# A change to a kernel

A Trainium2 kernel in Tile. Each change is traced through the code before it is run; then its result is given, and at the end why.

## The inputs

From the reference program:

~~~python
D_MODEL = 1024
BATCH = 1
SEQ = 1024
DEPTH = 1
PLE_DIM = 256
D_RG = D_MODEL // 2
RG_BLOCKS = 8
RG_BLOCK = D_RG // RG_BLOCKS
CONV_WIDTH = 4
RG_C = 8.0
D_HG = D_MODEL // 2
HG_HEAD_DIM = 128
HG_HEADS = D_HG // HG_HEAD_DIM
HG_CHUNK = 64
D_MIX = D_RG + D_HG
D_IN = 2 * D_RG + 4 * D_HG
EPS = 1e-6
DEPTH_2 = 2
CHUNK = 64
Q_BLOCK = 128
N_A = DEPTH_2 // 2
N_B = DEPTH_2 - N_A
ALPHA = (2.0 * DEPTH_2) ** 0.25
BETA = (8.0 * DEPTH_2) ** -0.25
A_HEAD_DIM = 64
A_HEADS = D_MODEL // A_HEAD_DIM
LORA_W = 64
LORA_A = 64
LORA_G = 128
GN_EPS = 64e-5
B_HEAD_DIM = 64
B_HEADS = D_MODEL // (2 * B_HEAD_DIM)
SUBLN_EPS = 1e-5
REL_BUCKETS = 32
REL_MAX_DIST = 128
D_FF = 4 * D_MODEL
LN_EPS = 1e-5
_drawn_inputs = setup_inputs
def setup_inputs(seed=0):
    out = dict(first_inputs(seed))
    for name, value in second_inputs(seed + 1).items():
        if name != "x":
            out[name + "_2"] = value
    return out
def setup_inputs(seed=0):
    import zlib
    import numpy as np
    out = dict(_drawn_inputs(seed))
    spreads = {}
    factors = {'rg_ba': 8.0,
     'rg_bx': 7.06,
     'hg_lb': 8.0,
     'ple_norm_w': 3.186,
     'b_ple_gate': 3.121,
     'a_w1_2': 8.0,
     'a_w2_2': 8.0,
     'a_a0_2': 7.095,
     'a_k_k_2': 6.255,
     'a_k_a_2': 5.414,
     'a_lnx_g_2': 5.913,
     'a_lnx_b_2': 8.0,
     'b_subln_g_2': 5.21}
    for name, (base, spread) in spreads.items():
        noise = np.random.default_rng([zlib.crc32(name.encode()), seed]).standard_normal(out[name].shape)
        drawn = base * np.exp(spread * noise) if base else spread * noise
        out[name] = __import__('jax').numpy.asarray(drawn.astype(out[name].dtype))
    for name, factor in factors.items():
        out[name] = (out[name] * factor).astype(out[name].dtype)
    return out
~~~

## The kernel

This version passes the check below. Parts that the changes do not touch are left out, as marked.

~~~python
import math
from contextlib import ExitStack
import concourse.bass as bass
from concourse import mybir
F32 = mybir.dt.float32
F32R = mybir.dt.float32r
I32 = mybir.dt.int32
AF = mybir.ActivationFunctionType
ALU = mybir.AluOpType
AX = mybir.AxisListType
PSUM = bass.MemoryType.PSUM
DRAM = bass.MemoryType.DRAM
P = 128
T = 1024
D = 1024
H2 = 512
NT = T // P
NK = D // P
# ... lines 19 to 28 left out
def half(h):
    return slice(h * H2, h * H2 + H2)
# ... lines 31 to 33 left out
    def tile(self, shape, dtype, tag, **kw):
        return self.pools.get(tag, self.pools.get(None)).tile(shape, dtype, tag=tag, **kw)
class Ring:
    def __init__(self, a, na, b, nb):
        self.a, self.na, self.b, self.n, self.at = a, na, b, na + nb, {}
    def tile(self, shape, dtype, tag, **kw):
        if tag == "wr":
            return self.a.tile(shape, dtype, tag=tag, **kw)
        i = self.at.get(tag, 0)
        self.at[tag] = i + 1
        return (self.a if i % self.n < self.na else self.b).tile(shape, dtype, tag=tag, **kw)
class Net:
    def __init__(self, tc, t, ctx):
        self.tc, self.nc, self.t, self.ctx = tc, tc.nc, t, ctx
# ... lines 48 to 50 left out
    def pool(self, ctx, name, bufs, side="left", space=None):
        kw = {} if space is None else {"space": space}
        if space is not DRAM:
            kw["reuse_waits"] = "tile"
        if space is None:
            kw["side"] = side
        return ctx.enter_context(self.tc.tile_pool(name=name, bufs=bufs, **kw))
# ... lines 58 to 83 left out
        hi = wp.tile([P, nk, n], F32R, tag="wh", name="wh")
# ... lines 85 to 90 left out
                raw = wp.tile([P, kk, width], F32, tag="wr", name="wr", bufs=self.wraw)
# ... lines 92 to 111 left out
            ps = pp.tile([P, 512], F32, tag="ax", name="psT", bufs=self.axb)
# ... lines 113 to 293 left out
            pr = pp.tile([P, 512], F32, tag="ax", name="pr")
            nc.tensor.matmul(out=pr, lhsT=self.gw["rg_wa"][:, j], rhs=y, start=True, stop=True)
            pi = pp.tile([P, 512], F32, tag="ax", name="pi")
# ... lines 297 to 368 left out
            pv = pp.tile([P, 512], F32, tag="ax", name="pv")
# ... lines 370 to 390 left out
            pk = pp.tile([P, 512], F32, tag="ax", name="pk")
# ... lines 392 to 395 left out
            psc = pp.tile([P, 512], F32, tag="ax", name="psc")
# ... lines 397 to 403 left out
            pds = [pp.tile([P, 512], F32, tag="ax", name="pd") for b in range(2)]
# ... lines 405 to 417 left out
            po = pp.tile([P, 512], F32, tag="ax", name="po")
# ... lines 419 to 437 left out
            py = pp.tile([P, 512], F32, tag="ax", name="py")
# ... lines 439 to 457 left out
            pt = ep.tile([P, 2, T], F32, name="pt")
            for m in range(NT):
                pm = wk.tile([P, 256], F32, tag="pm", name="pm", bufs=1)
                nc.sync.dma_start(out=pm, in_=t["p"][0, 0, m * P : m * P + P, :])
                ps = pp.tile([P, 512], F32, tag="ax", name="psp")
                for i in range(2):
                    self.transp(ps[:, cols(i)], pm[:, cols(i)])
                nc.scalar.copy(out=pt[:, :, cols(m)], in_=ps[:, :256].rearrange("p (a b) -> p a b", a=2))
            def act(k):
                return yh[:, k, cols(m)], yl[:, k, cols(m)]
            for q in range(4):
                c = slice(256 * q, 256 * q + 256)
                wh, wl = self.unit(wp, t["w_out"][0], 0, NK, [256 * q], 256)
                for m in range(NT):
                    ps = pp.tile([P, 512], F32, tag="mm", name="psm")[:, :256]
                    self.mm3(ps, act, lambda k: (wh[:, k], wl[:, k]), range(NK))
                    self.tt(X[m][:, c], X[m][:, c], ps, ALU.add)
                    if q < 3:
                        continue
                    hn = self.rms(wk, X[m], nw)
                    def put(g, ps, m=m):
                        self.split(yh[:, 4 * g : 4 * g + 4, cols(m)], yl[:, 4 * g : 4 * g + 4, cols(m)], ps)
                    self.tok_to_feat(pp, hn, put)
            fw = xhi.tile([P, D], F32, tag="nw", name="fw")
            nc.sync.dma_start(out=fw, in_=t["final_norm_w"].partition_broadcast(P))
            for q in range(4):
                c = slice(256 * q, 256 * q + 256)
                wh, wl = self.unit(wp, t["w_ple_gate"][0], 0, NK, [256 * q], 256)
                wpl = wk.tile([P, 2, 256], F32, tag="wpl", name="wpl")
                nc.sync.dma_start(out=wpl, in_=t["w_ple_proj"][0][:, c].rearrange("(k p) f -> p k f", p=P))
                bg = wk.tile([P, 256], F32, tag="pm", name="bg", bufs=1)
                nc.sync.dma_start(out=bg, in_=t["b_ple_gate"][0][c].partition_broadcast(P))
                for m in range(NT):
                    bank = pp.tile([P, 512], F32, tag="mm", name="psg")
                    ps, pq = bank[:, :256], bank[:, 256:]
                    self.mm3(ps, act, lambda k: (wh[:, k], wl[:, k]), range(NK))
                    for k in range(2):
                        nc.tensor.matmul(
                            out=pq, lhsT=pt[:, k, cols(m)], rhs=wpl[:, k], start=False, stop=k == 1, skip_group_check=True
                        )
                    g = wk.tile([P, 256], F32, tag="g", name="g")
                    self.tt(g, ps, bg, ALU.add)
                    self.act(g, g, AF.Sigmoid)
                    self.tt(g, pq, g, ALU.mult)
                    self.tt(X[m][:, c], X[m][:, c], g, ALU.add)
                    if q < 3:
                        continue
                    x1 = self.rms(wk, X[m], fw, X[m])
                    nc.sync.dma_start(out=x1d[m * P : m * P + P, :], in_=x1)
                    self.to_xf(pp, x1, xf, m)
        self.wcols = 1024
    def to_xf(self, pp, x1, xf, m):
        def put(g, ps):
            o = 1 + m % 4 * P
            self.nc.scalar.copy(out=xf[m // 4][:, 4 * g : 4 * g + 4, o : o + P], in_=ps)
            if m == 3:
                self.nc.scalar.copy(out=xf[1][:, 4 * g : 4 * g + 4, 0:1], in_=ps[:, :, P - 1 : P])
        self.tok_to_feat(pp, x1, put)
    def rms(self, wk, x, w, out=None):
        r = wk.tile([P, D], F32, tag="rms", name="rmsx", bufs=2)
        out = r if out is None else out
        ss = wk.tile([P, 1], F32, tag="ss", name="ss")
        self.act(r, x, AF.Square, accum_out=ss)
        self.ts(ss, ss, 1.0 / D, ALU.mult, EPS, ALU.add)
        rs = self.rsqrt(wk, ss, 1)
        self.stt(out, x, rs, w, ALU.mult, ALU.mult)
        return out
    def alloc3(self, ctx):
        p = self.pool(ctx, "c3", 1, side="right")
        self.sgh = p.tile([P, T], F32R, name="sgh")
        self.sgl = p.tile([P, T], F32R, name="sgl")
        self.pc = p.tile([P, NK, 16], F32, name="pc")
        self.bonus = p.tile([P, NT, 16], F32, name="bonus")
    def sigmoid(self, out, in_, bias=None):
        if bias is None:
            self.act(out, in_, AF.Tanh, scale=0.5)
        else:
            self.act(out, in_, AF.Tanh, scale=0.5, bias=bias)
        self.act(out, out, AF.Copy, scale=0.5, bias=0.5)
    def stage3a(self, cx, xf, abd, vd, wkv):
        nc, t = self.nc, self.t
        with ExitStack() as ctx:
            self.wraw = 2
# ... lines 541 to 547 stand in the diff
            pp = Tagged({k: self.pool(ctx, f"ps3{k}", 4, space=PSUM) for k in ("ax", None)})
            mu = self.vec["a_mu_2"]
            cst = {}
            mu1 = lp.tile([P, 6 * NK], F32, name="mu1")
            self.ts(mu1, mu, -1.0, ALU.mult, 1.0, ALU.add)
            def consts():
                cst["rk"] = rk = lp.tile([P, NK, 2], F32, name="selrk")
                for f in range(NK):
                    self.ts(rk[:, f], self.sel2, self.vec["a_r_k_2"][:, f : f + 1], ALU.mult)
                cst["hv"] = hv = lp.tile([P, 4, NK], F32, name="hv")
                self.ts(hv[:, 0], self.vec["a_w0_2"], 0.5, ALU.mult)
                self.ts(hv[:, 1], self.vec["a_a0_2"], 0.5, ALU.mult)
                self.ts(hv[:, 2], self.vec["a_k_a_2"], 0.5, ALU.mult)
                self.ts(hv[:, 3], self.vec["a_k_a_2"], -0.5, ALU.mult, 1.0, ALU.add)
                cst["b48"] = b48 = lp.tile([48, NK, P], F32R, name="b48")
                raw = wp.tile([P, D], F32, tag="wr", name="lraw", bufs=2)[:48]
                nc.sync.dma_start(out=raw, in_=t["c_b48"])
                nc.scalar.copy(out=b48, in_=raw.rearrange("h (f p) -> h f p", p=P))
                cst["w2"] = []
                for b, nm in enumerate(("a_w2_2", "a_a2_2")):
                    raw = wp.tile([P, D], F32, tag="wr", name="lraw", bufs=2)
                    for r in range(2):
                        nc.sync.dma_start(out=raw[64 * r : 64 * r + 64], in_=t[nm][0])
                    w = lp.tile([P, D], F32R, name=f"w2{b}")
                    l = slice(64 - 64 * b, 128 - 64 * b)
                    nc.scalar.copy(out=w, in_=raw)
                    self.tt(w[l], raw[l], w[l].bitcast(F32), ALU.subtract)
# ... lines 575 to 581 stand in the diff
                    m = mp.tile([P, 2, H2], F32R, tag="lm", name="lm")
                    mh, ml = m[:, 0], m[:, 1]
                else:
                    mh, ml = (mpe.tile([P, H2], F32R, tag=tag + n, name=tag + n) for n in "hl")
                self.split(mh, ml, x)
                return mh, ml
            def lora_w(nm, n):
                raw = wp.tile([P, NK, n], F32, tag="wr", name="lraw", bufs=2)
                nc.sync.dma_start(out=raw, in_=t[nm][0].rearrange("(k p) f -> p k f", p=P))
                wh = wp.tile([P, NK, P], F32R, tag="lwh", name="lwh", bufs=1)
                wl = wp.tile([P, NK, P], F32R, tag="lwl", name="lwl", bufs=1)
                if n == P:
                    self.split(wh, wl, raw)
                else:
                    h, l = (w.rearrange("p k (r f) -> p k r f", f=n) for w in (wh, wl))
                    self.split(h, l, raw.unsqueeze(2).to_broadcast([P, NK, P // n, n]))
                return wh, wl
            def lora1(ps, w, i, h, k, first, last):
                mx = mix1(i, k, h, "lm")
                self.mm3(ps, lambda _: (w[0][:, k], w[1][:, k]), lambda _: mx, range(1), first, last)
            def steps_mix(i, h, dst):
                return [lambda k=k: dst.append(mix1(i, k, h, "m")) for k in range(NK)]
            def phase(c):
                if c == "v":
                    return [("a_w_v_2", 2 * q * P, 2, 512 * nh, 512) for nh in range(2) for q in range(4)]
                return [(f"a_w_{c}_2", 0, NK, f * P, P) for f in range(NK)]
            units = [u for c in "vkrkvr" for u in phase(c)]
            loaded = []
            def unit(ahead=1):
                while units and len(loaded) <= ahead:
                    nm, r0, nk, c, n = units.pop(0)
                    loaded.append(self.unit(wp, t[nm][0], r0, nk, [c], n))
                return loaded.pop(0)
            def steps_v(h, xv):
                t0 = h * H2
                st = {}
                def step(nh, q):
                    if q == 0:
                        st["ps"] = [pp.tile([P, 512], F32, tag="ax", name="psv") for _ in range(4)]
                    ps = st["ps"]
                    wh, wl = unit()
                    for m in range(4):
                        self.mm3(
                            ps[m],
                            lambda k: (xv[2 * q + k][0][:, cols(m)], xv[2 * q + k][1][:, cols(m)]),
                            lambda k: (wh[:, k], wl[:, k]), range(2), q == 0, q == 3,
                        )
                        if q == 3:
                            v = wk.tile([P, 512], F32, tag="wk", name="v")
                            v3 = v.rearrange("p (b j n) -> p b j n", b=2, n=64)
                            nc.scalar.copy(out=v3, in_=ps[m].rearrange("p (j b n) -> p b j n", b=2, n=64))
                            nc.sync.dma_start(
                                out=vd[t0 + m * P : t0 + m * P + P, :, 256 * nh : 256 * nh + 256],
                                in_=v.rearrange("p (b x) -> p b x", b=2),
                            )
                return [lambda nh=nh, q=q: step(nh, q) for nh in range(2) for q in range(4)]
            def dense(x):
                wh, wl = unit()
                p = pp.tile([P, 512], F32, tag="mm", name="psrk", bufs=3)
                self.mm3(p, lambda k: (wh[:, k], wl[:, k]), lambda k: x[k], range(NK))
                return p
            def steps_k(xk, ks, n16):
                st = {}
                def step(f):
                    if f == 0:
                        st["pn"] = pp.tile([P, 512], F32, tag="lo", name="pn", bufs=1)[:48]
                    pn = st["pn"]
                    p = dense(xk)
                    kr = kp.tile([P, 512], F32, tag="kr", name="kr")
                    nc.scalar.copy(out=kr, in_=p)
                    sq = wk.tile([P, 512], F32, tag="wk", name="sq")
                    self.act(sq, p, AF.Square, scale=self.vec["a_k_k_2"][:, f : f + 1])
                    w = self.heads[:, 14 - 2 * f : 62 - 2 * f]
                    nc.tensor.matmul(out=pn, lhsT=w, rhs=sq, start=f == 0, stop=f == NK - 1)
                    ks.append(kr)
                    if f == NK - 1:
                        s, y, a = (wk.tile([P, 512], F32, tag="wk", name=n)[:48] for n in ("s16", "y16", "a16"))
                        self.ts(s, pn, 1e-24, ALU.max)
                        self.newton(y, a, s)
                        yr = lp.tile([48, 512], F32R, tag="n16", name="n16")
                        nc.scalar.copy(out=yr, in_=y)
                        self.tt(yr[32:48], y[32:48], yr[32:48].bitcast(F32), ALU.subtract)
                        n16.append(yr)
                return [lambda f=f: step(f) for f in range(NK)]
            def steps_wa(h, out):
                st = {}
                def step(i, k):
                    if k == 0:
                        st["ps"] = pp.tile([P, 512], F32, tag="lo", name="psl", bufs=1)
                        st["w"] = lora_w(("a_w1_2", "a_a1_2")[i], 64)
                    ps = st["ps"]
                    lora1(ps, st["w"], (1, 4)[i], h, k, k == 0, k == NK - 1)
                    if k == NK - 1:
                        x = wk.tile([P, H2], F32, tag="wk", name="sx")
                        self.act(x, ps, (AF.Tanh, AF.Copy)[i])
                        xh = lp.tile([P, H2], F32R, tag=f"th{i}", name="th")
                        if i == 0:
                            out.append(lp.tile([P, H2], F32R, tag="tl", name="tl"))
                        out.append(xh)
                        r = slice(64 * i, 64 * i + 64)
                        nc.scalar.copy(out=xh, in_=x)
                        self.tt(out[0][r], x[r], xh[r].bitcast(F32), ALU.subtract)
                return [lambda i=i, k=k: step(i, k) for i in range(2) for k in range(NK)]
            def steps_g(h):
                st = {}
                def step(k):
                    if k == 0:
                        st["ps"] = pp.tile([P, 512], F32, tag="lo", name="psl", bufs=1)
                        st["w"] = lora_w("a_g1_2", 128)
                    lora1(st["ps"], st["w"], 5, h, k, k == 0, k == NK - 1)
                    if k == NK - 1:
                        g = wk.tile([P, H2], F32, tag="wk", name="g")
                        self.sigmoid(g, st["ps"])
                        self.split(self.sgh[:, half(h)], self.sgl[:, half(h)], g)
                return [lambda k=k: step(k) for k in range(NK)]
            def steps_r(h, xr, ks, n16, la):
                tail = []
                def step(f):
# ... lines 700 to 710 stand in the diff
                        for z in sd[len(sd) * i // len(main) : len(sd) * (i + 1) // len(main)]:
                            z()
                    s()
            def solves(q):
                kw = {"tag": "mm", "bufs": 3} if q else {"tag": "ax"}
                s = w.solve(q, lambda name: pp.tile([P, 512], F32, name=name, **kw))
                if q:
                    w.rest, s["subs"], s["finish"] = s["subs"][0:] + s["finish"], s["subs"][:0], []
                return s["scores"] + s["start"] + s["subs"] + s["finish"]
            xs = {"k": [], "v": []}
            loaded.append(None)
            unit()
            weave(steps_mix(3, 0, xs["v"]))
            ks, n16, la, xr = [], [], [], []
            weave(steps_v(0, xs["v"]), steps_mix(2, 0, xs["k"]), steps_wa(0, la))
            consts()
            weave(steps_k(xs["k"], ks, n16), steps_mix(0, 0, xr), steps_g(0))
            cx.close()
            w = wkv()
            xs = {"k": [], "v": []}
            mixes = steps_mix(2, 1, xs["k"])
            weave(steps_r(0, xr, ks, n16, la), mixes[:3])
            for z in mixes[3:]:
                z()
            ks, n16, la, xr = [], [], [], []
            weave(steps_k(xs["k"], ks, n16), steps_mix(3, 1, xs["v"]), steps_g(1), solves(0))
            weave(steps_v(1, xs["v"]), steps_mix(0, 1, xr), steps_wa(1, la), [lambda: None] * 0 + solves(1))
            weave(steps_r(1, xr, ks, n16, la))
        return w
    def newton(self, y, a, x):
        self.ts(y.bitcast(I32), x.bitcast(I32), -0.5, ALU.mult, MAGIC, ALU.add)
        for _ in range(3):
            self.tt(a, x, y, ALU.mult)
            self.stt(a, a, -0.5, y, ALU.mult, ALU.mult)
            self.stt(y, a, 1.5, y, ALU.add, ALU.mult)
    def time_mix_pe(self, pp, f, n16, la, cst):
        nc = self.nc
        tl = la[0]
        ps = []
        for b in range(2):
            r = slice(64 * b, 64 * b + 64)
            w = cst["w2"][b]
            p = pp.tile([P, 512], F32, tag="ax", name="psl2")
            nc.tensor.matmul(out=p, lhsT=w[:, cols(f)], rhs=la[1 + b], start=True, stop=False)
            nc.tensor.matmul(out=p, lhsT=w[r, cols(f)], rhs=tl[r], start=False, stop=True)
            ps.append(p)
        pn = pp.tile([P, 512], F32, tag="ax", name="pnb")
        nc.tensor.matmul(out=pn, lhsT=cst["b48"][:, f], rhs=n16, start=True, stop=True)
        return ps[0], ps[1], pn
    def time_mix(self, wk, mp, f, h, pr, kr, ps, cst, abd):
        nc = self.nc
        pw, pa, pn = ps
        hv = cst["hv"]
        def tmp(name):
            return wk.tile([P, 512], F32, tag="wk", name=name)
        def v3(x):
            return x.rearrange("p (c n) -> p c n", n=64)
        fc = slice(f, f + 1)
        sg = tmp("sg")
        self.sigmoid(sg, pw, hv[:, 0, fc])
        ta = tmp("ta")
        self.act(ta, pa, AF.Tanh, scale=0.5, bias=hv[:, 1, fc])
        kk = tmp("kk")
        self.stt(kk, kr, self.vec["a_k_k_2"][:, fc], pn, ALU.mult, ALU.mult)
        cs = tmp("cs")
        art = wk.tile([P, 8, 2, 64], F32, tag="ab", name="art", bufs=2)
        bkt = mp.tile([P, 2, H2], F32R, tag="lm", name="bkt").bitcast(F32)
        bkt = bkt.rearrange("p a b -> p (a b)").rearrange("p (c a x) -> p c a x", a=2, x=64)
        nc.vector.tensor_tensor_scan(out=cs, data0=self.scan, data1=sg, initial=0.0, op0=ALU.mult, op1=ALU.add)
        pt = wk.tile([P, 8, 65], F32, tag="pt", name="pt", bufs=2)
        nc.gpsimd.memset(pt[:, :, 0:1], 1.0)
        self.act(pt[:, :, 1:65], v3(cs), AF.Exp, scale=-WDEC)
        ip = sg
        self.act(ip, cs, AF.Exp, scale=WDEC)
        nc.scalar.copy(out=self.pc[:, f, 8 * h : 8 * h + 8], in_=pt[:, :, 64])
        aa, rr, bb, kt = art[:, :, 0], art[:, :, 1], bkt[:, :, 0], bkt[:, :, 1]
        self.tt(aa, v3(kk), pt[:, :, 0:64], ALU.mult)
        self.stt(kk, ta, 1.0, kk, ALU.add, ALU.mult)
        self.act(ta, ta, AF.Identity, scale=hv[:, 2, fc], bias=hv[:, 3, fc])
        self.stt(bb, v3(kk), -0.5, v3(ip), ALU.mult, ALU.mult)
        self.tt(ta, kr, ta, ALU.mult)
        self.tt(kt, v3(ta), v3(ip), ALU.mult)
        self.tt(rr, v3(pr), pt[:, :, 1:65], ALU.mult)
        pd = ip
        self.tt(v3(pd), rr, kt, ALU.mult)
        for n, x in enumerate((art, bkt)):
            nc.sync.dma_start(out=abd[n, f * P : f * P + P, 8 * h : 8 * h + 8], in_=x)
        return f, h, pd, cst
    def time_mix_bonus(self, pp, f, h, pd, cst):
        nc = self.nc
        pb = pp.tile([P, 512], F32, tag="ax", name="pb")
        for m in range(4):
            nc.tensor.matmul(out=pb[:, 2 * m : 2 * m + 2], lhsT=pd[:, cols(m)], rhs=cst["rk"][:, f], start=True, stop=True)
        nc.scalar.copy(
            out=self.bonus[:, 4 * h : 4 * h + 4, 2 * f : 2 * f + 2], in_=pb[:, 0:8].rearrange("p (m n) -> p m n", n=2)
        )
    def stage3b(self, abd, vd, yod, wkv):
        nc, t = self.nc, self.t
        NC, GQ = T // 64, wkv.GQ
# ... lines 810 to 910 left out
    def wkv_values(self, qp, c, vd):
        keys = (slice(0, 64), slice(64, 128))
        sv, uv = [], []
        for b in range(2):
            x = qp.tile([P, 2, 8, 64], F32, tag=f"suv{b}", name="suv")
            self.nc.sync.dma_start(
                out=x[keys[1 - b]].rearrange("p s j v -> p s (j v)"),
                in_=vd[c * 64 : c * 64 + 64, b].unsqueeze(1).to_broadcast([64, 2, H2]),
# ... lines 919 to 1071 left out
    def feat_pool(self, ctx):
        tp = self.pool(ctx, "mxt", 1)
        return tuple(tp.tile([P, NK, T], F32R, name=f"mx{n}") for n in "hl")
    def tail(self, fx, wa, srcd, pre, pd, w, resd, ln1, w1, w2, ln2, outd, feats):
# ... lines 1076 to 1080 left out
        with ExitStack() as ctx:
# ... lines 1082 to 1123 left out
            def load(p):
                for q in (2 * p, 2 * p + 1):
                    us[q] = [self.unit(wp, w, H2 * n, 4, [256 * q], 256) for n in range(2)]
# ... lines 1127 to 1224 left out
    def attention(self, ctx, cx, fx, wa, pd, stripd, kqd, fxd, w, resd):
        nc, t = self.nc, self.t
        xh, xl = fx
        with ExitStack() as c2:
# ... lines 1229 to 1256 left out
            def value(p, m):
                if m == 0:
                    vst["u"] = [self.unit(wa, t["b_w_kv_2"], H2 * n, 4, [D + 256 * p], 256) for n in range(2)]
# ... lines 1260 to 1276 left out
            ek = right("wke", 2)
# ... lines 1278 to 1331 left out
    def attn_head(self, j, h, kp, qp, bp, kqd, stripd, st):
# ... lines 1333 to 1345 left out
        qa = qp.tile([P, 2, H2], F32R, tag="qa", name="qa")
        qc = qp.tile([P, 2, H2], F32R, tag="qc", name="qc")
# ... lines 1348 to 1351 left out
    def attn_heads(self, ek, wk, kp, qp, bp, pt, pd, V, hs, fill, last, turn, fx, kqd, stripd, fxd):
        nc = self.nc
        with ExitStack() as c2:
# ... lines 1355 to 1375 left out
            def weights(j, qb):
                nk = P * (qb + 1)
                mx = ek.tile([P, 2], F32, tag="mx", name="mx", bufs=4)
                sm = ek.tile([P, 2], F32, tag="sm", name="sm", bufs=4)
                es = []
                if nk <= 512:
# ... lines 1382 to 1385 left out
                    nc.vector.tensor_reduce(out=mx, in_=ps[:, :, :nk], axis=AX.X, op=ALU.max, negate=True)
                else:
                    pss = []
                    off = P if nk == 640 else 0
                    for s in range(2):
# ... lines 1391 to 1393 left out
                        nc.vector.tensor_reduce(out=mx[:, s : s + 1], in_=ps, axis=AX.X, op=ALU.max, negate=True)
                        pss.append(ps)
                for s in range(2):
                    e = ek.tile([P, T], F32, tag="e", name="e", bufs=4)[:, :nk]
                    self.act(e, pss[s], AF.Exp, bias=mx[:, s : s + 1], accum_out=sm[:, s : s + 1])
# ... lines 1399 to 1405 left out
                pt = ek.tile([P, NT, P], F32, tag="pt", name="pt")
# ... lines 1407 to 1467 left out
    def run(self, out):
        tc, t, nc = self.tc, self.t, self.nc
        ctx = self.ctx
# ... lines 1471 to 1477 left out
        vd = dram("vd", [T, 2, H2])
# ... lines 1479 to 1483 left out
        with ExitStack() as c3:
            with ExitStack() as c2:
                with ExitStack() as c1:
# ... lines 1487 to 1493 left out
                    xf = [
                        self.pool(c, f"xf{h}", 1, side="right").tile([P, NK, H2 + 1], F32, name=f"xf{h}")
# ... lines 1496 to 1507 left out
        self.tail(
# ... lines 1509 to 1513 left out
        self.tail(
# ... lines 1515 to 1630 left out
def consts():
    import numpy as np
    c = np.zeros((P, 958), np.float32)
    i = np.arange(P)
    c[:, 0:128] = np.eye(P)
    same = (i[:, None] // 64) == (i[None, :] // 64)
    c[:, 128:256] = same & (i[:, None] <= i[None, :])
    s, tq = (i % 64)[:, None], np.arange(64)[None, :]
    c[:, 256:320] = s < tq
    c[:, 320:384] = s <= tq
    for o in (398, 430):
        c[:, o] = i < 64
        c[:, o + 1] = i >= 64
    c[:, 446:958] = (np.arange(512) % 64 != 0)[None, :]
    rel = np.arange(384) - 255
    n = np.abs(rel)
    nf = np.maximum(n, 1).astype(np.float32)
    large = 8 + (np.log(nf / np.float32(8)) / np.float32(math.log(16.0)) * np.float32(8)).astype(np.int32)
    bucket = np.where(rel > 0, 16, 0) + np.where(n < 8, n, np.minimum(large, 15))
    oh = (np.arange(32)[:, None] == bucket[None, :]).astype(np.float32)
    b48 = (np.arange(48)[:, None] % 32 == (np.arange(D) // 64)[None, :]).astype(np.float32)
    return {"c_cst": c, "c_bucket": oh, "c_b48": b48}
# ... lines 1653 to 1659 left out
def kernel(**inputs):
# ... lines 1661 to 1667 left out
    data.update(consts())
# ... lines 1669 to 1676 left out
~~~

## The check

Each version is built for the chip and then run in the instruction-level simulator with its race detector on. The run must end, and the outputs must be finite and agree with the reference within bounds. A version can fail by a data race, a semaphore race, a deadlock, NaN or inf, wrong values, a read of memory that it has not written, or a refusal by the build. The simulator fills memory that was never written with NaN and refuses most reads of bytes that still belong to an earlier tile. Tile gives a tile its slot at its first write; tiles of one tag take their slots in the order in which the code first writes them, while other ready work may be reordered; a deadlock over slots is found when the kernel is built.

## Change 1, to the kernel above

~~~diff
--- before.py
+++ after.py
@@ -541,7 +541,7 @@
             wp = self.pool(ctx, "w3", 3)
             mpe = self.pool(ctx, "mix", 10)
             lp = self.pool(ctx, "lora", 1)
-            wke = self.pool(ctx, "wk3", 9)
+            wke = self.pool(ctx, "wk3", 7)
             kp = self.pool(ctx, "ks", NK)
             mp = self.pool(ctx, "lmix", 2)
             wk = Tagged({"wk": wke, None: self.pool(ctx, "wk3b", 2)})
@@ -575,7 +575,7 @@
                     cst["w2"].append(w)
             def mix1(i, k, h, tag):
                 c = 8 * i + k
-                x = wk.tile([P, H2], F32, tag="wk", name="mx")
+                x = wke.tile([P, H2], F32, tag="mx", name="mx", bufs=2)
                 self.act(x, xf[h][:, k, 0:H2], AF.Copy, scale=mu[:, c : c + 1])
                 self.stt(x, xf[h][:, k, 1 : H2 + 1], mu1[:, c : c + 1], x, ALU.mult, ALU.add)
                 if tag == "lm":
@@ -700,11 +700,11 @@
                     if f < NK:
                         ps = self.time_mix_pe(pp, f, n16[0], la, cst)
                         pr = dense(xr)
-                    if len(tail) > 1 or f >= NK:
+                    if tail and f <= NK:
                         self.time_mix_bonus(pp, *tail.pop(0))
                     if f < NK:
                         tail.append(self.time_mix(wk, mp, f, h, pr, ks[f], ps, cst, abd))
-                return [lambda f=f: step(f) for f in range(NK + 2)]
+                return [lambda f=f: step(f) for f in range(NK + 1)]
             def weave(main, *sides):
                 for i, s in enumerate(main):
                     for sd in sides:
~~~

### Trace

1. The hunks in order.
 - Hunk 1: pool `wk3` (`wke`) gets a default of 7 buffers instead of 9. This concerns tag "wk", tiles [P, 512] F32.
 - Hunk 2: in `mix1`, `x` moves from tag "wk" to a new tag "mx" in `wke`, with `bufs=2`.
 - Hunk 3: in `steps_r`, the bonus condition becomes `if tail and f <= NK`, and the step list shrinks from `NK + 2` = 10 to `NK + 1` = 9. This touches `tail`, PSUM tag "ax", the life of `pd`, and the spacing in `weave`.

2. Space of hunks 1 and 2. One [P, 512] F32 tile takes 2048 bytes per partition. Before: 9 × 2048 = 18432. After: 7 × 2048 + 2 × 2048 = 18432. The sum is unchanged. `wke` is a local of `stage3a`, bound before `mix1` runs, and it is the pool itself, so the call does not pass through `Tagged`. The keywords `tag`, `name`, `bufs` are those that `wp.tile(..., tag="wr", name="lraw", bufs=2)` gives to a pool.

3. Do two "mx" slots suffice? `self.act(x, ...)` is the first write and covers all 512 columns; `self.stt(x, ..., x, ...)` rewrites them; `self.split(mh, ml, x)` is the last use. `mix1` returns only `mh, ml`. No "mx" tile outlives its call, so the third needs the first released, whose readers stand earlier in the code. Even one slot would make progress.

4. Bonus bookkeeping by hand.
 - f=0: `tail` is empty, no bonus; `time_mix(0)` is appended.
 - f=1: bonus(0) is popped, then 1 is appended.
 - f=4: bonus(3) is popped, then 4 is appended.
 - f=7: bonus(6) is popped, then 7 is appended.
 - f=8: `f < NK` is false, bonus(7) is popped, `tail` is empty.
 
 Eight bonuses fill columns `2 * f : 2 * f + 2` for f 0 to 7, all 16 columns. The missing tenth step had nothing left to do.

5. Do seven "wk" slots suffice in `time_mix`? Its first writes are in the order sg, ta, kk, cs. `ip = sg` and `pd = ip` keep sg's slot until the bonus. At step f the bonus of f-1 is emitted before `time_mix(f)`, so in code order only the four new tiles are live. Number sg(f-1) as n: cs(f) is n+7, the first tile of step f that would need sg(f-1)'s slot in a rotation of seven. The reader `lhsT=pd[:, cols(m)]` is already emitted. Tile n+4, sg(f), reuses n-3, which is ta(f-2), consumed by `self.tt(kt, v3(ta), ...)`. There is no cycle.

6. Other "wk" users. `steps_k` holds at most `s, y, a`, three tiles; the `sq` before them is read by a matmul emitted in the same step. `steps_v` writes a `v` and issues its DMA at once, four times at q=3. `sx` and `g` are consumed inside their steps. Woven sides run whole closures between main closures, so these counts do not stack beyond three, or four with `time_mix`. Seven hold them.

7. PSUM tag "ax", four banks. At step f `time_mix_pe` takes psl2, psl2, pnb; these stay live until `time_mix(f)`, emitted after the bonus. `pb` is the fourth. Could `pb` lack a bank? Three held plus one is exactly four, and the three banks of step f-1 are freed by `time_mix(f-1)`, already emitted. At f=1 this bonus is new: banks are 3 for step 0, which release without needing PE work still to come, then 3 + 1. It fits. `psrk` sits under "mm" with its own 3 banks.

8. Is `pd` ready in time? TensorE reaches bonus(f-1) after `dense` of step f. `pd` needs `pr` and `ps` of f-1, all earlier matmuls, plus `kr`. The dependency is tracked on the tile and only stalls TensorE longer.

9. Weave spacing with 9 main steps and `mixes[:3]`. Pool `mix` has 10 slots per tag; `xr` holds 8, all read by every `dense` through f=7, so the third mix is the eleventh tile and its slot comes free only with `dense` of f=7. Index 0: 3·(i+1)//9 reaches 1 at i=2. Index 1: at i=5. Index 2: at i=8, before step 8 but after step 7. The last `dense(xr)` is in step 7. An emission one step earlier would have locked; here it closes. With 10 steps it fell at i=9. All three are emitted, and `for z in mixes[3:]` adds five, so `xs["k"]` has eight in order.

10. The second half: `weave(steps_r(1, ...))` has no sides, so nothing is dropped. `solves(0)` and `solves(1)` hang on other main lists, whose lengths are unchanged. The body of `w.solve` is left out; its PSUM tags and counts do not change.

11. Weighing. No fault was found. The riskiest new placement is the third mix at i=8, closed by `if f < NK` with the last `dense(xr)` at f=7; next is the reuse of sg's slot among seven, closed by the bonus preceding `time_mix`. The arithmetic is the same in values. The forecast is a pass.

Verdict before the run: it passes the check (chance of passing: 93 in 100).

### Result

The version deadlocked.

~~~text
DeadlockException: Deadlock detected!
Tile pt_6734 (needed by I-6735, InstMemset from kernel.py::781) is waiting for a slot of tag 'pt' (without tag= or offset=, a tile's tag is its name) of pool 'wk3b' (bufs=2); all of that tag's slots are held by pt_6585, pt_6656.
Tile lwh_5817 (needed by I-5819, InstTensorCopy from kernel.py::70) is waiting for a slot of tag 'lwh' (without tag= or offset=, a tile's tag is its name) of pool 'w3' (bufs=1); all of that tag's slots are held by lwh_5568.
Tile psv_5839 (needed by I-5849, InstMatmult from kernel.py::103) is waiting for a slot of tag 'ax' of pool 'ps3ax' (bufs=4); all of that tag's slots are held by psv_5590, psv_5591, psv_5592, psv_5593.
Tile mh_5682 (needed by I-5684, InstTensorCopy from kernel.py::70) is waiting for a slot of tag 'mh' (without tag= or offset=, a tile's tag is its name) of pool 'mix' (bufs=10); all of that tag's slots are held by mh_5505, mh_5512, mh_5519, mh_5526, mh_5533, mh_5540, mh_5547, mh_5554, mh_5561, mh_5627.
Tile wr_6015 (needed by I-6016, InstDMACopy from kernel.py::93) is waiting for a slot of tag 'wr' (without tag= or offset=, a tile's tag is its name) of pool 'w3' (bufs=2); all of that tag's slots are held by lraw_5815, wr_5955.
Tile wh_5953 (needed by I-5957, InstTensorCopy from kernel.py::70) is waiting for a slot of tag 'wh' (without tag= or offset=, a tile's tag is its name) of pool 'w3' (bufs=3); all of that tag's slots are held by wh_5765, wh_5843, wh_5898.
Tile mx_5741 (needed by I-5742, InstActivation from kernel.py::59) is waiting for a slot of tag 'mx' (without tag= or offset=, a tile's tag is its name) of pool 'wk3' (bufs=2); all of that tag's slots are held by mx_5679, mx_5734.
If the tiles on a line above must be live at the same time, raise bufs= for their tag or give some of them another tag.
  line 1673, in kernel: with tile.TileContext(nc, schedule_with_timeline_sim=True) as tc, ExitStack() as ctx:
~~~

## Trying a fix

Tag 'mx' has two slots, set by `bufs=2` in `mix1`. During the first `steps_v`, pool 'mix' holds eight xv tiles and two mixes, mh_5561 and mh_5627. mh_5682 waits for `xv[0]`, last read at nh=1, q=0. So mx_5679 and mx_5734 stay held, and the lora mix mx_5741 waits. It feeds `sx`, which precedes the four `v` tiles in tag 'wk'; unwritten `v` tiles keep psv_5590 to psv_5593, so psv_5839 and that last read never come. A third slot breaks the circle. A 'wk' fault stands behind it: `g` follows seven `sq` tiles, which wait for `pn`, which needs the bank that `g` must empty. That takes eight 'wk' slots, so `g` moves to 'mx', and the byte total stays.

~~~diff
--- before.py
+++ after.py
@@ -542,5 +542,5 @@
             mpe = self.pool(ctx, "mix", 10)
             lp = self.pool(ctx, "lora", 1)
-            wke = self.pool(ctx, "wk3", 7)
+            wke = self.pool(ctx, "wk3", 6)
             kp = self.pool(ctx, "ks", NK)
             mp = self.pool(ctx, "lmix", 2)
@@ -576,5 +576,5 @@
             def mix1(i, k, h, tag):
                 c = 8 * i + k
-                x = wke.tile([P, H2], F32, tag="mx", name="mx", bufs=2)
+                x = wke.tile([P, H2], F32, tag="mx", name="mx", bufs=3)
                 self.act(x, xf[h][:, k, 0:H2], AF.Copy, scale=mu[:, c : c + 1])
                 self.stt(x, xf[h][:, k, 1 : H2 + 1], mu1[:, c : c + 1], x, ALU.mult, ALU.add)
@@ -691,5 +691,5 @@
                     lora1(st["ps"], st["w"], 5, h, k, k == 0, k == NK - 1)
                     if k == NK - 1:
-                        g = wk.tile([P, H2], F32, tag="wk", name="g")
+                        g = wke.tile([P, H2], F32, tag="mx", name="g", bufs=3)
                         self.sigmoid(g, st["ps"])
                         self.split(self.sgh[:, half(h)], self.sgl[:, half(h)], g)
~~~

Two blocked mixes leave one 'mx' slot for the lora, so `sx`, the `v` tiles and nh=1 follow. In `steps_k`, the last `dense` needs only `sq` 0 to 4 written, given three psrk banks; six 'wk' slots cover that. It frees the mixes, then `g` empties the 'lo' bank for `pn`. `time_mix` writes four tiles after the previous bonus. Space stays at 18432 bytes. The left-out solve body is the remaining risk; a pass is likely. Chance of passing: 87 in 100.

The patched version passed the check.

The pass confirms that three "mx" slots, six "wk" slots and `g` on "mx" together clear the deadlock in the check; the patched version was not run on a chip. No run tried a hunk alone, so the `g` fault is derived and the need for its move unproven. The patch cures the fault. The separate tag, the shorter tail and 18432 bytes stay; "wk" gives up one more slot.

## Why change 1 failed

By the check's rule, tiles of one tag are first written in code order. A tile that cannot be written yet, here `sx`, therefore holds back the `v` copies while slots are free. The message does not name that link. Before the change, the two stalled mixes shared nine "wk" slots with the rest, which left room for the lora mixes, `sx` and `v`.

The same rule gives the second fault, which no run showed. In `steps_k`, `psl` and `pn` share tag "lo" with one bank, so all `sq` tiles written before `g` stay held until `g` has been written from `psl`. Nine shared slots covered that too: the last `dense` needs only five `sq` tiles written, and it frees the stalled mixes before `g` needs a slot.

On a chip. The build stops while the instructions are being ordered, so no program exists and nothing reaches a chip.

On a chip. The build stops while the instructions are being ordered, so no program exists and nothing reaches a chip.

The trace in hindsight. Step 3 went wrong: "Even one slot would make progress". It assumed that the readers of `x` can run because they stand earlier in the code. The reader `self.split(mh, ml, x)` also writes `mh, ml`, whose slots may be freed only by later code.

Step 9 counted the ten `mix` slots, but only for `steps_r`. The same count in the weave over `steps_v(0, ...)`, with `bufs=2` and the order of `sx` before `v`, would have shown the cycle. Its "An emission one step earlier would have locked" is unsupported: a split waiting for a slot freed by later code is what the passing kernel already does in that weave.

Step 6 is incomplete. It counts live "wk" tiles but not their order. It also takes each `sq` as read in its own step, although the matmul that reads it writes `pn`, which waits for the one "lo" bank. Up to seven `sq` tiles can then be held, more than the "three, or four with `time_mix`" of that step. `g` then needs an eighth slot, so its "Seven hold them" is false too.

Step 11's "No fault was found" rests on these gaps. The bonus change cleared in steps 4, 7 and 8 stands in the patched version, and so does the space total of step 2, split as six and three.

To carry over. When a temporary moves to its own tag with few slots, check whether its last reader writes a tile whose slot only later code frees. Count how many such stalled temporaries precede that code, and follow what the next one blocks through tags written in code order. Make the same count for the tag that lost slots.
